# A change to a kernel

A Trainium2 kernel in Tile. Each change is traced through the code before it is run; then its result is given, and at the end why.

## The inputs

From the reference program:

~~~python
D_MODEL = 2048
BATCH = 1
SEQ = 256
DEPTH = 1
ATTN_WIDTH = D_MODEL // 2
CONV_WIDTH = D_MODEL - ATTN_WIDTH
HEAD_DIM = 128
N_HEADS = ATTN_WIDTH // HEAD_DIM
IN_COLS = 3 * ATTN_WIDTH + 2 * CONV_WIDTH
BLOCK = 256
TOP_BLOCKS = 3
Q_CHUNK = 16
CONV_K = 31
N_BUCKETS = 32
MAX_DISTANCE = 128
N_GROUPS = 4
EXPERTS_PER_GROUP = 8
N_EXPERTS = N_GROUPS * EXPERTS_PER_GROUP
EXPERT_TOP_K = 2
D_EXPERT = 256
PLE_DIM = 256
ALPHA = (2 * DEPTH) ** 0.25
BETA = (8 * DEPTH) ** -0.25
LN_EPS = 1e-5
kernel_name = "hymba_moba_conformer_hmoe_deepnorm"
_drawn_inputs = setup_inputs
def setup_inputs(seed: int = 0) -> dict:
    key = jax.random.key(seed)
    ks = jax.random.split(key, 24)
    f32 = jnp.float32
    nrm = lambda k, shape, s: jax.random.normal(k, shape, f32) * s
    return {
        "x": nrm(ks[0], (BATCH, SEQ, D_MODEL), 1.0),
        "p": nrm(ks[1], (DEPTH, BATCH, SEQ, PLE_DIM), 1.0),
        "w_in": nrm(ks[2], (DEPTH, D_MODEL, IN_COLS), D_MODEL ** -0.5),
        "conv_w": nrm(ks[3], (DEPTH, CONV_K, CONV_WIDTH), CONV_K ** -0.5),
        "conv_b": nrm(ks[4], (DEPTH, CONV_WIDTH), 0.02),
        "conv_ln_g": 1.0 + nrm(ks[5], (DEPTH, CONV_WIDTH), 0.02),
        "conv_ln_b": nrm(ks[6], (DEPTH, CONV_WIDTH), 0.02),
        "w_out": nrm(ks[7], (DEPTH, ATTN_WIDTH + CONV_WIDTH, D_MODEL), BETA * D_MODEL ** -0.5),
        "rel_bias": nrm(ks[8], (N_BUCKETS, N_HEADS), 0.5),
        "ln1_g": 1.0 + nrm(ks[9], (DEPTH, D_MODEL), 0.02),
        "ln1_b": nrm(ks[10], (DEPTH, D_MODEL), 0.02),
        "router_g_w": nrm(ks[11], (DEPTH, D_MODEL, N_GROUPS), D_MODEL ** -0.5),
        "router_g_b": nrm(ks[12], (DEPTH, N_GROUPS), 0.01),
        "router_e_w": nrm(ks[13], (DEPTH, D_MODEL, N_EXPERTS), D_MODEL ** -0.5),
        "router_e_b": nrm(ks[14], (DEPTH, N_EXPERTS), 0.01),
        "expert_w_gu": nrm(ks[15], (DEPTH, N_EXPERTS, D_MODEL, 2 * D_EXPERT), D_MODEL ** -0.5),
        "expert_w_down": nrm(ks[16], (DEPTH, N_EXPERTS, D_EXPERT, D_MODEL), BETA * D_EXPERT ** -0.5),
        "ln2_g": 1.0 + nrm(ks[17], (DEPTH, D_MODEL), 0.02),
        "ln2_b": nrm(ks[18], (DEPTH, D_MODEL), 0.02),
        "ple_w": nrm(ks[19], (DEPTH, PLE_DIM, D_MODEL), 0.5 * PLE_DIM ** -0.5),
        "ple_gate_w": nrm(ks[20], (DEPTH, D_MODEL, D_MODEL), D_MODEL ** -0.5),
    }
def setup_inputs(seed=0):
    import zlib
    import numpy as np
    out = dict(_drawn_inputs(seed))
    spreads = {}
    factors = {'conv_b': 3.532,
     'conv_ln_g': 6.003,
     'conv_ln_b': 5.896,
     'router_g_b': 6.491,
     'router_e_b': 5.383,
     'ln2_g': 2.909,
     'ln2_b': 2.928}
    for name, (base, spread) in spreads.items():
        noise = np.random.default_rng([zlib.crc32(name.encode()), seed]).standard_normal(out[name].shape)
        drawn = base * np.exp(spread * noise) if base else spread * noise
        out[name] = __import__('jax').numpy.asarray(drawn.astype(out[name].dtype))
    for name, factor in factors.items():
        out[name] = (out[name] * factor).astype(out[name].dtype)
    return out
~~~

## The kernel

This version passes the check below. Parts that the changes do not touch are left out, as marked.

~~~python
# ... lines 1 to 4 stand in the diff
from concourse import mybir
from concourse._compat import with_exitstack
F32 = mybir.dt.float32
F32R = mybir.dt.float32r
I32 = mybir.dt.int32
AF = mybir.ActivationFunctionType
ALU = mybir.AluOpType
AX = mybir.AxisListType
SP = mybir.EngineType.SP
P = 128
T = 256
NT = 2
D = 2048
KT = D // P
NH = 8
CT = 8
CONV_K = 31
NE = 32
EPG = 8
NG = 4
CH = 512
NCH = D // CH
NB = 32
EPS = 1e-5
# ... lines 29 to 43 stand in the diff
    me = NB // 2
    nf = np.maximum(n, me).astype(np.float32)
    large = me + (np.log(nf / np.float32(me)) / np.log(128 / me) * (NB - me)).astype(np.int32)
    large = np.minimum(large, NB - 1)
    return np.where(n < me, n, large)
def _constants():
    cols, where = [], {}
    def put(name, a):
# ... lines 52 to 56 left out
    put("ident", np.eye(P))
    put("ones", np.ones((P, P)))
    put("tri", (p[:, None] < p[None, :]).astype(np.float32))
    put("st64", (p[:, None] % 64 == np.arange(64)[None]).astype(np.float32))
    put("st32", (p[:, None] % 32 == np.arange(32)[None]).astype(np.float32))
    put("iota", np.tile(np.arange(P), (P, 1)))
    put("descg", np.tile(NG - np.arange(NG), (P, 1)))
    put("desce", np.tile(NE - np.arange(NE), (P, 1)))
    e = np.arange(NE)
    st = np.isin(e, STATIC)
    kmul = np.where(st, 0, NE)
    kadd = np.where(st, -1 - e, NE - 1 - e)
    put("kmul", np.tile(kmul, (P, 1)))
    put("kadd", np.tile(kadd, (P, 1)))
# ... lines 71 to 77 left out
    oh = np.zeros((NB + 1, 384), np.float32)
    oh[_t5_bucket(dist), i] = (dist >= 0)
    oh[NB] = dist < 0
# ... lines 81 to 84 left out
_SMALLS = (("convw", CT * CONV_K), ("convb", CT), ("clng", CT), ("clnb", CT), ("relb", NH),
           ("rw", KT * 36), ("rb", 36), ("g1c", KT), ("b1c", KT), ("pT", 2 * T))
_SW, _o = {}, 0
for _n, _s in _SMALLS:
    _SW[_n] = (_o, _s)
    _o += _s
_SN = _o
_SE = _SW["rw"][0]
_RN = _SW["pT"][0] - _SE
@with_exitstack
def tile_trunk(ctx, tc, xT, x, smalls, consts, win_m, win_v, wout, lnrows,
               gu, dn, plew, wgate, out):
    nc = tc.nc
    PE, ACT, DVE, POOL = nc.tensor, nc.scalar, nc.vector, nc.gpsimd
    @contextmanager
    def later(off):
        p = tc.cur_priority
# ... lines 102 to 107 stand in the diff
    dram = ctx.enter_context(tc.tile_pool(name="dram", bufs=1, space=bass.MemoryType.DRAM))
    wsp = ctx.enter_context(tc.tile_pool(name="ws", bufs=WSB))
    rp = ctx.enter_context(tc.tile_pool(name="rp", bufs=1, side="right"))
    NC1 = _CE
    cst = base.tile([P, NC1], F32, name="cst")
    z = [base.tile([P, D], F32, name=f"z{t}") for t in range(NT)]
    epsc = base.tile([P, 1], F32, name="epsc")
    DVE.memset(epsc, EPS)
    stM, stA, stB = ExitStack(), ExitStack(), ExitStack()
    mp = stM.enter_context(tc.tile_pool(name="mp", bufs=1, side="right"))
    ap = stA.enter_context(tc.tile_pool(name="ap", bufs=1))
    cst2 = ap.tile([P, _CONST.shape[1] - NC1], F32, name="cst2")
    sml = ap.tile([P, _SE], F32, name="sml")
    def C(name):
        o, n = _CW[name]
        return cst[:, o:o + n] if o < NC1 else cst2[:, o - NC1:o - NC1 + n]
# ... lines 124 to 126 left out
    def pst(shape, name, tag):
        return ps.tile(shape, F32, tag=tag, bufs={"g": 4, "d": 2, "x": 2}[tag], name=name)
    def load(src, name):
        t = ringp.tile([P, D], F32, tag="ring", name=name)
        nc.sync.dma_start(t, src)
        return t
    def split(src, h, l):
        ACT.copy(h, src)
        DVE.tensor_tensor(l, src, h.bitcast(F32), op=ALU.subtract)
    def wsplit(src, name):
        h = wsp.tile([P, CH], F32R, tag="wh", name=f"{name}h")
        l = wsp.tile([P, CH], F32R, tag="wl", name=f"{name}l")
        split(src, h, l)
        return h, l
    def mm3(o, lh, ll, rh, rl, start, stop):
        PE.matmul(o, lh, rh, start=start, stop=False)
        PE.matmul(o, lh, rl, start=False, stop=False)
        PE.matmul(o, ll, rh, start=False, stop=stop)
    def rstd_of(var, r, tmp):
        ACT.activation(r, var, AF.Sqrt, bias=epsc, scale=1.0)
        DVE.reciprocal(r, r)
        DVE.tensor_scalar(tmp, var, EPS, None, op0=ALU.add)
        DVE.tensor_tensor(tmp, tmp, r, op=ALU.mult)
        DVE.tensor_tensor(tmp, tmp, r, op=ALU.mult)
        DVE.tensor_scalar(tmp, tmp, -0.5, 1.5, op0=ALU.mult, op1=ALU.add)
        DVE.tensor_tensor(r, r, tmp, op=ALU.mult)
    wa0 = load(win_m[24], "wa0")
    xstage = [ringp.tile([P, D], F32, tag="ring", name=f"xT{i}") for i in range(2)]
# ... lines 155 to 230 left out
    def conv_norm():
# ... lines 232 to 244 left out
        for c in range(CT):
            DVE.tensor_tensor(yall[:, c], yall[:, c], crs, op=ALU.mult)
            cs = ap.tile([P, T], F32, tag="sg", bufs=2, name=f"cs{c}")
# ... lines 248 to 250 left out
    for h in range(NH):
# ... lines 252 to 259 left out
        qT = ap.tile([P, T], F32, tag="qT", bufs=2, name=f"qT{h}")
        kT = ap.tile([P, T], F32, tag="kT", bufs=2, name=f"kT{h}")
        ACT.copy(qT, pq)
        ACT.copy(kT, pk)
        s = pst([P, CH], f"s{h}", "x")
        PE.matmul(s[:, 0:P], qT[:, 0:P], kT[:, 0:P], start=True, stop=True)
        PE.matmul(s[:, P:P + T], qT[:, P:T], kT, start=True, stop=True)
        pr = ap.tile([P, 3 * P], F32, tag="pr", bufs=2, name=f"pr{h}")
        DVE.scalar_tensor_tensor(pr[:, 0:P], s[:, 0:P], SCALE, biasn[:, h, P:T], op0=ALU.mult, op1=ALU.add)
        DVE.scalar_tensor_tensor(pr[:, P:], s[:, P:P + T], SCALE, biasn[:, h], op0=ALU.mult, op1=ALU.add)
        nm = ap.tile([P, 2], F32, tag="nm", bufs=2, name=f"nm{h}")
        DVE.tensor_reduce(nm[:, 0:1], pr[:, 0:P], axis=AX.X, op=ALU.max, negate=True)
        DVE.tensor_reduce(nm[:, 1:2], pr[:, P:], axis=AX.X, op=ALU.max, negate=True)
# ... lines 273 to 279 stand in the diff
        tp = pst([P, CH], f"tp{h}", "x")
        for i in range(3):
            PE.transpose(tp[:, i * P:(i + 1) * P], pr[:, i * P:(i + 1) * P], C("ident"))
        pt = ap.tile([P, 3 * P], F32, tag="pt", bufs=2, name=f"pt{h}")
        ACT.copy(pt, tp[:, :3 * P])
        av = pst([P, CH], f"av{h}", "d")[:, :T]
        hs = slice(h * P, (h + 1) * P)
        PE.matmul(av, v[0][:, hs], pt[:, 0:T], start=True, stop=False)
# ... lines 288 to 293 stand in the diff
        o, n = _SW[name]
        return rw[:, o - _SE:o - _SE + n]
    lng = bp.tile([P, D], F32, name="lng")
    lnb = bp.tile([P, D], F32, name="lnb")
    st1 = [bp.tile([P, NCH, 6], F32, name=f"st1{t}") for t in range(NT)]
    def stats(zt, st, c):
        DVE.bn_stats(st[:, c], zt[:, c * CH:(c + 1) * CH])
    def router_setup():
# ... lines 302 to 312 stand in the diff
        gbp = pst([P, 2, 36], "gbp", "x")
        PE.matmul(gbp[:, 0], C("ones"), gbs[:, 0], start=True, stop=True)
        PE.matmul(gbp[:, 1], C("ones"), gbs[:, 1], start=True, stop=False)
        PE.matmul(gbp[:, 1], C("ones")[0:1], R_("rb")[0:1], start=False, stop=True)
        gb = bp.tile([P, 2, 36], F32, name="gb")
        ACT.copy(gb, gbp)
        return gW, gb
    lgp = pst([P, CH], "lgp", "g")[:, :T]
    for c in range(NCH):
        o = [pst([P, CH], f"po{c}{t}", "g") for t in range(NT)]
        for gi, g in enumerate((2, 3, 0, 1)):
            w = load(wout[c, g], f"wo{c}{g}")
            for k in range(4):
                kt = g * 4 + k
                wh, wl = wsplit(w[:, k * CH:(k + 1) * CH], f"wso{c}{kt}")
                for t in range(NT):
                    ts_ = slice(t * P, (t + 1) * P)
                    mm3(o[t], mixh[kt][:, ts_], mixl[kt][:, ts_], wh, wl,
                        gi == 0 and k == 0, gi == 3 and k == 3)
        if c == 0:
            gW, gb = router_setup()
        zT = bp.tile([P, 4, T], F32, tag="zT", bufs=2, name=f"zT{c}")
        for t in range(NT):
            cs = slice(c * CH, (c + 1) * CH)
            DVE.scalar_tensor_tensor(z[t][:, cs], z[t][:, cs], ALPHA, o[t], op0=ALU.mult, op1=ALU.add)
            stats(z[t], st1[t], c)
            tp = pst([P, 4, P], f"zp{t}{c}", "x")
            for k in range(4):
                kt = c * 4 + k
                PE.transpose(tp[:, k], z[t][:, kt * P:(kt + 1) * P], C("ident"))
            ACT.copy(zT[:, :, t * P:(t + 1) * P], tp)
        for k in range(4):
            kt = c * 4 + k
# ... lines 346 to 515 stand in the diff
            gs = [gu[i, g] for g in range(4)]
            ds_ = [dn[i, k] for k in range(2)]
        else:
            e = nc.values_load(order[0:1, i:i + 1], engines=[SP], min_val=0, max_val=NE - 1,
                               skip_runtime_bounds_check_because="an expert's index from a permutation")
            gs = [gu[bass.ds(e, 1), g].rearrange("o p f -> (o p) f") for g in range(4)]
            ds_ = [dn[bass.ds(e, 1), k].rearrange("o p f -> (o p) f") for k in range(2)]
        return f"{kind[0]}{i}", gs, ds_
    def activate(nat, w, name):
        at = rp.tile([P, T], F32, tag="at", bufs=2, name=f"at{name}")
# ... lines 526 to 578 stand in the diff
                    poss[:, t, r0:r0 + G].unsqueeze(2).to_broadcast([P, G, M]), op=ALU.is_equal)
                if G > 1:
                    DVE.tensor_copy(S[:, t, b, P:W], S[:, t, b, :W - P].bitcast(F32))
                DVE.tensor_tensor(
                    Sw[:, t].rearrange("p (g m) -> p g m", g=G),
                    S[:, t, b, :P].bitcast(F32).rearrange("p (g m) -> p g m", g=G),
                    combs[:, t, r0:r0 + G].unsqueeze(2).to_broadcast([P, G, M]), op=ALU.mult)
# ... lines 586 to 595 stand in the diff
                kt = q * 2 + k
                i = 0
                for t in range(NT):
                    for hx in (hh, hl):
                        PE.matmul(xp[:, k].rearrange("p (b s) -> p b s", b=2),
# ... lines 601 to 614 stand in the diff
        st = {128: None, 64: "st64", 32: "st32"}[M]
        srcs = [sources(("rank", r0 + e)) for e in range(G)]
        folds = []
        for e in range(G):
            _, gs, _ = srcs[e]
            s0 = b * P + e * M
            pg = pst([P, CH], f"pg{name}{e}", "g")
            for g in range(4):
                gp = load(gs[g], f"gu{name}{e}{g}")
                for k in range(4):
                    kt = g * 4 + k
                    j = kt % G
                    PE.matmul(pg[j * M:(j + 1) * M], XT[kt // 2][:, kt % 2, s0:s0 + M],
                              gp[:, k * CH:(k + 1) * CH],
                              start=kt < G, stop=kt >= KT - G, tile_position=(0, j * M) if G > 1 else None)
                yield
# ... lines 631 to 641 left out
        at = activate(nat, w, name)
        tp = pst([P, 2, P], f"atp{name}", "x")
# ... lines 644 to 660 left out
        for e in range(G):
            _, _, ds_ = srcs[e]
            dp = [load(ds_[k], f"dn{name}{e}{k}") for k in range(2)]
            for q in range(4 // G):
# ... lines 665 to 671 left out
                for n in range(q * G, (q + 1) * G):
                    j = (n + e) % G
                    js = slice(j * M, (j + 1) * M)
                    split(dps[js], Yh[n][js], Yl[n][js])
            yield
            yield
        for n in range(NCH):
            for t in range(NT):
                o = pst([P, CH], f"so{name}{n}{t}", "x")
                ts_ = slice(t * P, (t + 1) * P)
                sct = tabs[n % G]
                PE.matmul(o, sct[:, ts_], Yh[n], start=True, stop=False)
                PE.matmul(o, sct[:, ts_], Yl[n], start=False, stop=True)
                zs = z[t][:, n * CH:(n + 1) * CH]
                DVE.tensor_tensor(zs, zs, o, op=ALU.add)
                if done:
                    done(t, n)
    st2 = [rp.tile([P, NCH, 6], F32, name=f"st2{t}") for t in range(NT)]
# ... lines 690 to 697 stand in the diff
            if i + 1 < len(PAIRS):
# ... lines 699 to 707 stand in the diff
                next(s0)
                m += 1
                for _ in range((n + 1) * 6 // 16 - n * 6 // 16):
                    next(s1)
                    m += 1
                if m >= DENSE_EVERY:
                    m -= DENSE_EVERY
                    next(sd, None)
            for _ in s1:
                pass
            for _ in s0:
                m += 1
                if m >= DENSE_EVERY:
                    m -= DENSE_EVERY
                    next(sd, None)
        else:
            n = 0
            for st_ in (s0, s1):
                for _ in st_:
                    n += 1
                    if n % 4 == 2:
                        next(sd, None)
        for _ in sd:
# ... lines 731 to 758 stand in the diff
                for t in range(NT):
                    ts_ = slice(t * P, (t + 1) * P)
                    mm3(o[t], h2h[:, kt, ts_], h2l[:, kt, ts_], wh, wl, kt == 0, kt == KT - 1)
        for t in range(NT):
            sg = dp_.tile([P, CH], F32, tag="osg", bufs=4, name=f"osg{c}{t}")
            ACT.activation(sg, o[t], AF.Sigmoid)
            DVE.tensor_tensor(sg, sg, ple[t][:, cs], op=ALU.mult)
            DVE.tensor_tensor(sg, sg, z[t][:, cs], op=ALU.add)
            nc.sync.dma_start(out[t * P:(t + 1) * P, cs], sg)
def _layout(i):
# ... lines 769 to 773 left out
    d["xT"] = f(xx.T.reshape(2, 8, P, T).transpose(0, 2, 1, 3).reshape(2, P, D))
    d["x"] = f(xx)
    sm = np.zeros((P, _SN), np.float32)
# ... lines 777 to 817 left out
~~~

## The check

Each version is built for the chip and then run in the instruction-level simulator with its race detector on. The run must end, and the outputs must be finite and agree with the reference within bounds. A version can fail by a data race, a semaphore race, a deadlock, NaN or inf, wrong values, a read of memory that it has not written, or a refusal by the build. The simulator fills memory that was never written with NaN and refuses most reads of bytes that still belong to an earlier tile. Tile gives a tile its slot at its first write; tiles of one tag take their slots in the order in which the code first writes them, while other ready work may be reordered; a deadlock over slots is found when the kernel is built.

## Change 1, to the kernel above

~~~diff
--- before.py
+++ after.py
@@ -1,4 +1,5 @@
 from contextlib import ExitStack, contextmanager, nullcontext
+from itertools import chain
 import numpy as np
 import concourse.bass as bass
 import concourse.tile as tile
@@ -29,15 +30,15 @@
 ALPHA = 2.0 ** 0.25
 SCALE = P ** -0.5
 RING = 6
-STATIC = ()
-PAIRS = (((16, 32), (4, 128), 0), ((8, 64), (10, 64), 1), ((20, 32), (5, 128), 2),
-         ((12, 64), (14, 64), None), ((24, 32), (6, 128), 3), ((28, 32), (7, 128), None))
+STATIC = (0,)
+PAIRS = (((15, 32), (3, 128), 0), ((7, 64), (9, 64), 1), ((19, 32), (4, 128), 2),
+         ((11, 64), (13, 64), None), ((23, 32), (5, 128), None), ((27, 32), (6, 128), None))
+AFF_LATE = 0
 CONV_LATE = 600
 CNORM_AT, CNORM_LATE = 2, 300
 DENSE_EVERY = 4
 GATHER_LATE = 0
 EXP_AT = 4
-PLE_LATE = 0
 WSB = 3
 def _t5_bucket(n):
     n = np.maximum(n, 0)
@@ -102,6 +103,21 @@
         tc.cur_priority = p + off
         yield
         tc.cur_priority = p
+    @contextmanager
+    def in_order():
+        traced = nc.cur_bb.bb.instructions
+        mark = traced[-1]
+        yield
+        start = next(k for k in reversed(range(len(traced))) if traced[k] is mark) + 1
+        prev = {}
+        for i in traced[start:]:
+            if i.engine in (PE.engine, ACT.engine, DVE.engine):
+                if i.engine in prev:
+                    tc.add_manual_dep(
+                        i, prev[i.engine].name,
+                        mybir.DependencyInfo(mybir.DependencyClass.NoSync, mybir.DependencyReason.DATA),
+                        reason="in_order")
+                prev[i.engine] = i
     base = ctx.enter_context(tc.tile_pool(name="base", bufs=1))
     ringp = ctx.enter_context(tc.tile_pool(name="ring", bufs=RING))
     ps = ctx.enter_context(tc.tile_pool(name="ps", bufs=1, space=bass.MemoryType.PSUM))
@@ -273,7 +289,7 @@
         sm = ap.tile([P, 2], F32, tag="sm", bufs=2, name=f"sm{h}")
         with tc.issue_after(last_silu.ins) if h >= EXP_AT else nullcontext():
             ACT.activation(pr[:, 0:P], pr[:, 0:P], AF.Exp, bias=nm[:, 0:1], accum_out=sm[:, 0:1])
-            ACT.activation(pr[:, P:], pr[:, P:], AF.Exp, bias=nm[:, 1:2], accum_out=sm[:, 1:2])
+            last_exp = ACT.activation(pr[:, P:], pr[:, P:], AF.Exp, bias=nm[:, 1:2], accum_out=sm[:, 1:2])
         DVE.reciprocal(sm, sm)
         DVE.tensor_scalar(pr[:, 0:P], pr[:, 0:P], sm[:, 0:1], None, op0=ALU.mult)
         DVE.tensor_scalar(pr[:, P:], pr[:, P:], sm[:, 1:2], None, op0=ALU.mult)
@@ -288,6 +304,10 @@
         PE.matmul(av[:, P:], v[1][:, hs], pt[:, T:], start=False, stop=True)
         split(av, mixh[h], mixl[h])
     stA.close()
+    dum = rp.tile([P, 1], F32, name="dum")
+    with tc.issue_after(last_exp.ins):
+        ACT.activation(dum, epsc, AF.Sqrt)
+    sp = ctx.enter_context(tc.tile_pool(name="sp", bufs=1))
     bp = stB.enter_context(tc.tile_pool(name="bp", bufs=1))
     rw = bp.tile([P, _RN], F32, name="rw")
     def R_(name):
@@ -302,11 +322,14 @@
         nc.sync.dma_start(rw, smalls[:, _SE:_SE + _RN])
         nc.sync.dma_start(lng, lnrows[0:1].to_broadcast([P, D]))
         nc.sync.dma_start(lnb, lnrows[1:2].to_broadcast([P, D]))
+        ACT.mul(lng, lng, ALPHA)
+        ACT.mul(lnb, lnb, ALPHA)
         rw3 = R_("rw").rearrange("p (k n) -> p k n", k=KT)
-        gW = bp.tile([P, KT, 36], F32, name="gW")
-        bW = bp.tile([P, KT, 36], F32, name="bW")
+        gW = rw3
+        bW = bp.tile([P, 4, T], F32, tag="zT", bufs=2, name="bW")
+        bW = bW.rearrange("p k t -> p (k t)")[:, :KT * 36].rearrange("p (k n) -> p k n", k=KT)
+        DVE.tensor_tensor(bW, rw3, R_("b1c").unsqueeze(2).to_broadcast([P, KT, 36]), op=ALU.mult)
         DVE.tensor_tensor(gW, rw3, R_("g1c").unsqueeze(2).to_broadcast([P, KT, 36]), op=ALU.mult)
-        DVE.tensor_tensor(bW, rw3, R_("b1c").unsqueeze(2).to_broadcast([P, KT, 36]), op=ALU.mult)
         gbs = bp.tile([P, 2, 36], F32, name="gbs")
         DVE.tensor_reduce(gbs[:, 0], gW.rearrange("p k n -> p n k"), axis=AX.X, op=ALU.add)
         DVE.tensor_reduce(gbs[:, 1], bW.rearrange("p k n -> p n k"), axis=AX.X, op=ALU.add)
@@ -346,170 +369,63 @@
             PE.matmul(lgp[:36], gW[:, kt], zT[:, k], start=kt == 0, stop=kt == KT - 1)
     stM.close()
     hp = ctx.enter_context(tc.tile_pool(name="hp", bufs=1, side="right"))
-    def norm_stats(st, pool, name):
-        mv = pool.tile([P, 2], F32, name=f"mv{name}")
-        DVE.bn_aggr(mv, st)
-        r = pool.tile([P, 1], F32, name=f"r{name}")
-        tmp = pool.tile([P, 1], F32, name=f"rt{name}")
-        rstd_of(mv[:, 1:2], r, tmp)
-        return mv, r
+    def norm_stats(sts, pool, name):
+        mv = pool.tile([P, NT, 2], F32, name=f"mv{name}")
+        for t in range(NT):
+            DVE.bn_aggr(mv[:, t], sts[t])
+        r = pool.tile([P, NT], F32, name=f"r{name}")
+        tmp = pool.tile([P, NT], F32, name=f"rt{name}")
+        rstd_of(mv[:, :, 1], r, tmp)
+        nmr = pool.tile([P, NT], F32, name=f"nmr{name}")
+        DVE.scalar_tensor_tensor(nmr, mv[:, :, 0], -1.0, r, op0=ALU.mult, op1=ALU.mult)
+        return [(mv[:, t, 0:1], r[:, t:t + 1], nmr[:, t:t + 1]) for t in range(NT)]
     def transposed(zt, t, c, Th, Tl, name):
         tp = pst([P, 4, P], f"tr{name}{t}{c}", "x")
         for k in range(4):
             kt = c * 4 + k
             PE.transpose(tp[:, k], zt[:, kt * P:(kt + 1) * P], C("ident"))
         split(tp, Th[:, c * 4:c * 4 + 4, t * P:(t + 1) * P], Tl[:, c * 4:c * 4 + 4, t * P:(t + 1) * P])
-    mvr = [norm_stats(st1[t], bp, f"n1{t}") for t in range(NT)]
     hTh = hp.tile([P, KT, T], F32R, name="hTh")
     hTl = hp.tile([P, KT, T], F32R, name="hTl")
-    hh = [hp.tile([P, D], F32R, name=f"hh{t}") for t in range(NT)]
-    hl = [hp.tile([P, D], F32R, name=f"hl{t}") for t in range(NT)]
+    stH = ExitStack()
+    hhp = stH.enter_context(tc.tile_pool(name="hhp", bufs=1, side="right"))
+    hh = [hhp.tile([P, D], F32R, name=f"hh{t}") for t in range(NT)]
+    hl = [hhp.tile([P, D], F32R, name=f"hl{t}") for t in range(NT)]
     gbc = rp.tile([P, 2, KT], F32, name="gbc")
     DVE.tensor_copy(gbc[:, 0], R_("g1c"))
     DVE.tensor_copy(gbc[:, 1], R_("b1c"))
     def first_norm(c):
         cs = slice(c * CH, (c + 1) * CH)
         for t in range(NT):
-            mv, r = mvr[t]
-            DVE.tensor_scalar(z[t][:, cs], z[t][:, cs], mv[:, 0:1], r, op0=ALU.subtract, op1=ALU.mult)
-            split(z[t][:, cs], hh[t][:, cs], hl[t][:, cs])
+            ACT.activation(z[t][:, cs], z[t][:, cs], AF.Identity, bias=mvr[t][2], scale=mvr[t][1])
+    def turn(c):
+        return [pst([P, 2, T], f"trh{c}{j}", "x") for j in range(2)]
+    def turn_one(tp, c, j):
+        for k in range(2):
+            kt = c * 4 + j * 2 + k
+            for t in range(NT):
+                PE.transpose(tp[j][:, k, t * P:(t + 1) * P], z[t][:, kt * P:(kt + 1) * P], C("ident"))
+    def affine_one(tp, tmp, c, j, k, eng):
+        kt = c * 4 + j * 2 + k
+        g_, b_ = gbc[:, 0, kt:kt + 1], gbc[:, 1, kt:kt + 1]
+        if eng is DVE:
+            DVE.tensor_scalar(tmp[:, j * 2 + k], tp[j][:, k], g_, b_, op0=ALU.mult, op1=ALU.add)
+        else:
+            ACT.activation(tmp[:, j * 2 + k], tp[j][:, k], AF.Identity, bias=b_, scale=g_)
+    def first_split(c, t, eng=None):
+        cs = slice(c * CH, (c + 1) * CH)
+        if eng is DVE:
+            DVE.tensor_copy(hh[t][:, cs], z[t][:, cs])
+        else:
+            ACT.copy(hh[t][:, cs], z[t][:, cs])
+        DVE.tensor_tensor(hl[t][:, cs], z[t][:, cs], hh[t][:, cs].bitcast(F32), op=ALU.subtract)
     def first_affine(c):
         cs = slice(c * CH, (c + 1) * CH)
         for t in range(NT):
             DVE.tensor_tensor(z[t][:, cs], z[t][:, cs], lng[:, cs], op=ALU.mult)
             DVE.tensor_tensor(z[t][:, cs], z[t][:, cs], lnb[:, cs], op=ALU.add)
-            transposed(z[t], t, c, hTh, hTl, "h")
-            ACT.mul(z[t][:, cs], z[t][:, cs], ALPHA)
-    def behind(ins):
-        return tc.issue_after(ins.ins)
-    lgT = bp.tile([36, T], F32, name="lgT")
-    ACT.copy(lgT, lgp[:36])
-    lps = pst([P, NT, 36], "lps", "d")
-    for t in range(NT):
-        PE.transpose(lps[:, t], lgT[:, t * P:(t + 1) * P], C("ident")[:36, :36])
-    lg = bp.tile([P, NT, 36], F32, name="lg")
-    nmu = bp.tile([P, NT], F32, name="nmu")
-    for t in range(NT):
-        mv, r = mvr[t]
-        DVE.tensor_scalar(nmu[:, t:t + 1], mv[:, 0:1], -1.0, None, op0=ALU.mult)
-        DVE.scalar_tensor_tensor(lg[:, t], gb[:, 0], nmu[:, t:t + 1], lps[:, t], op0=ALU.mult, op1=ALU.add)
-        DVE.scalar_tensor_tensor(lg[:, t], lg[:, t], r, gb[:, 1], op0=ALU.mult, op1=ALU.add)
-    G_ = lg[:, :, 0:NG]
-    E_ = lg[:, :, NG:]
-    def rt(name, n, pool=None):
-        return (pool or bp).tile([P, NT, n], F32, name=name)
-    def bc(a, n):
-        return a.to_broadcast([P, NT, n])
-    def cb(name, n):
-        return C(name).unsqueeze(1).to_broadcast([P, NT, n])
-    def first_max(src, desc, n, name):
-        m = rt(f"{name}m", 1)
-        DVE.tensor_reduce(m, src, axis=AX.X, op=ALU.max)
-        q = rt(f"{name}q", n)
-        DVE.tensor_tensor(q, src, bc(m, n), op=ALU.is_equal)
-        DVE.tensor_tensor(q, q, cb(desc, n), op=ALU.mult)
-        mq = rt(f"{name}mq", 1)
-        DVE.tensor_reduce(mq, q, axis=AX.X, op=ALU.max)
-        oh = rt(f"{name}oh", n)
-        DVE.tensor_tensor(oh, q, bc(mq, n), op=ALU.is_equal)
-        return m, oh
-    gm, goh = first_max(G_, "descg", NG, "g")
-    gd = rt("gd", NG)
-    DVE.tensor_tensor(gd, G_, bc(gm, NG), op=ALU.subtract)
-    ACT.activation(gd, gd, AF.Exp)
-    pg_ = rt("pg_", 1)
-    DVE.tensor_reduce(pg_, gd, axis=AX.X, op=ALU.add)
-    gmask = rt("gmask", NG)
-    DVE.tensor_scalar(gmask, goh, -1.0, 1e30, op0=ALU.add, op1=ALU.mult)
-    el = rt("el", NE)
-    for t in range(NT):
-        DVE.tensor_tensor(el[:, t].rearrange("p (g e) -> p g e", g=NG),
-                          E_[:, t].rearrange("p (g e) -> p g e", g=NG),
-                          gmask[:, t].unsqueeze(2).to_broadcast([P, NG, EPG]), op=ALU.add)
-    m1, oh1 = first_max(el, "desce", NE, "e")
-    el2 = rt("el2", NE)
-    DVE.tensor_scalar(el2, oh1, -2e30, None, op0=ALU.mult)
-    DVE.tensor_tensor(el2, el2, el, op=ALU.add)
-    m2, oh2 = first_max(el2, "desce", NE, "f")
-    rr = rt("rr", 1)
-    DVE.tensor_tensor(rr, m2, m1, op=ALU.subtract)
-    ACT.activation(rr, rr, AF.Exp)
-    den = rt("den", 1)
-    DVE.tensor_scalar(den, rr, 1.0, None, op0=ALU.add)
-    DVE.tensor_tensor(den, den, pg_, op=ALU.mult)
-    c1 = rt("c1", 1)
-    DVE.reciprocal(c1, den)
-    c2 = rt("c2", 1)
-    DVE.tensor_tensor(c2, c1, rr, op=ALU.mult)
-    Aas = rt("Aas", NE)
-    aas = DVE.tensor_tensor(Aas, oh1, oh2, op=ALU.add)
-    comb = rt("comb", NE, rp)
-    cmb2 = rt("cmb2", NE)
-    DVE.tensor_tensor(comb, oh1, bc(c1, NE), op=ALU.mult)
-    DVE.tensor_tensor(cmb2, oh2, bc(c2, NE), op=ALU.mult)
-    DVE.tensor_tensor(comb, comb, cmb2, op=ALU.add)
-    cnt = pst([P, CH], "cnt", "d")
-    PE.matmul(cnt[:, 0:NE], C("ones"), Aas[:, 0], start=True, stop=False)
-    PE.matmul(cnt[:, 0:NE], C("ones"), Aas[:, 1], start=False, stop=True)
-    PE.matmul(cnt[:NE, 64:65], Aas[:, 0], C("ones")[:, 0:1], start=True, stop=False)
-    PE.matmul(cnt[:NE, 64:65], Aas[:, 1], C("ones")[:, 0:1], start=False, stop=True)
-    pos = pst([P, NT, NE], "pos", "d")
-    PE.matmul(pos[:, 0], C("tri"), Aas[:, 0], start=True, stop=True)
-    PE.matmul(pos[:, 1], C("ones"), Aas[:, 0], start=True, stop=False)
-    PE.matmul(pos[:, 1], C("tri"), Aas[:, 1], start=False, stop=True)
-    krow = bp.tile([NE, NE], F32, name="krow")
-    DVE.tensor_tensor(krow, cnt[:NE, 0:NE], C("kmul")[:NE], op=ALU.mult)
-    DVE.tensor_tensor(krow, krow, C("kadd")[:NE], op=ALU.add)
-    kcol = bp.tile([NE, 1], F32, name="kcol")
-    DVE.tensor_scalar(kcol, cnt[:NE, 64:65], C("kmulc")[:NE], C("kaddc")[:NE], op0=ALU.mult, op1=ALU.add)
-    kgt = bp.tile([NE, NE], F32, name="kgt")
-    DVE.tensor_scalar(kgt, krow, kcol, None, op0=ALU.is_gt)
-    rank = bp.tile([NE, 1], F32, name="rank")
-    DVE.tensor_reduce(rank, kgt, axis=AX.X, op=ALU.add)
-    perm = bp.tile([NE, NE], F32, name="perm")
-    DVE.tensor_scalar(perm, C("iota")[:NE, :NE], rank, None, op0=ALU.is_equal)
-    ordp = pst([P, CH], "ordp", "d")
-    PE.matmul(ordp[0:1, 0:NE], C("ecol")[:NE], perm, start=True, stop=True)
     order = rp.tile([1, NE], I32, name="order")
-    odi = DVE.tensor_copy(order, ordp[0:1, 0:NE])
-    pm = rt("pm", NE)
-    DVE.tensor_scalar(pm, pos, 1.0, None, op0=ALU.add)
-    DVE.tensor_tensor(pm, pm, Aas, op=ALU.mult)
-    DVE.tensor_scalar(pm, pm, -1.0, None, op0=ALU.add)
-    tps = pst([P, CH], "tps", "d")
-    for t in range(NT):
-        PE.transpose(tps[:NE, t * P:(t + 1) * P], pm[:, t], C("ident"))
-        PE.transpose(tps[:NE, T + t * P:T + (t + 1) * P], comb[:, t], C("ident"))
-    tsb = bp.tile([NE, 2 * T], F32, name="tsb")
-    ACT.copy(tsb, tps[:NE])
-    srt = pst([P, 2, NT, NE], "srt", "d")
-    for i in range(2):
-        for t in range(NT):
-            PE.matmul(srt[:, i, t], tsb[:, i * T + t * P:i * T + (t + 1) * P], perm, start=True, stop=True)
-    sc = rp.tile([P, 2, NT, NE], F32, name="sc")
-    DVE.tensor_copy(sc, srt)
-    poss = sc[:, 0]
-    combs = sc[:, 1]
-    with behind(aas):
-        first_norm(0)
-    with behind(odi):
-        for c in range(1, NCH):
-            first_norm(c)
-    pT = bp.tile([P, 2, T], F32, name="pT")
-    o_ = _SW["pT"][0]
-    pdr = dram.tile([NT, P, D], F32, name="pdr")
-    with later(PLE_LATE):
-        pw = [load(plew[k], f"pw{k}") for k in range(2)]
-        nc.sync.dma_start(pT, smalls[:, o_:o_ + 2 * T].rearrange("p (k t) -> p k t", k=2))
-        for t in range(NT):
-            for c in range(NCH):
-                cs = slice(c * CH, (c + 1) * CH)
-                pl = pst([P, CH], f"pl{c}{t}", "g")
-                for k in range(2):
-                    PE.matmul(pl, pT[:, k, t * P:(t + 1) * P], pw[k][:, cs], start=k == 0, stop=k == 1)
-                ple = bp.tile([P, CH], F32, tag="ple", bufs=3, name=f"ple{t}{c}")
-                ACT.copy(ple, pl)
-                nc.gpsimd.dma_start(pdr[t, :, cs], ple)
+    comb = rp.tile([P, NT, NE], F32, name="comb")
     def sources(src):
         kind, i = src
         if kind == "static":
@@ -526,53 +442,200 @@
         ACT.activation(at, nat[:, :T], AF.Silu)
         DVE.scalar_tensor_tensor(at, at, w, nat[:, T:], op0=ALU.mult, op1=ALU.mult)
         return at
-    def dense(src, cw_):
-        name, gs, ds_ = sources(src)
-        F = [pst([P, CH], f"F{name}_{t}", "g") for t in range(NT)]
-        for g in range(4):
-            gp = load(gs[g], f"gu{name}{g}")
-            for k in range(4):
-                kt = g * 4 + k
-                wh, wl = wsplit(gp[:, k * CH:(k + 1) * CH], f"wsg{name}{kt}")
+    class Dense:
+        def __init__(self, src, cw_):
+            self.cw_ = cw_
+            self.name, self.gs, self.ds_ = sources(src)
+            self.gp, self.ws = {}, {}
+            self.at = 0
+        def fetch(self, g):
+            self.gp[g] = load(self.gs[g], f"gu{self.name}{g}")
+        def fetch_down(self):
+            self.dp = [load(self.ds_[k], f"dn{self.name}{k}") for k in range(2)]
+        def prep(self, kt):
+            if kt // 4 not in self.gp:
+                self.fetch(kt // 4)
+            k = kt % 4
+            self.ws[kt] = wsplit(self.gp[kt // 4][:, k * CH:(k + 1) * CH], f"wsg{self.name}{kt}")
+        def mm(self, kt):
+            if kt == 0:
+                self.F = [pst([P, CH], f"F{self.name}_{t}", "g") for t in range(NT)]
+            wh, wl = self.ws.pop(kt)
+            for t in range(NT):
+                ts_ = slice(t * P, (t + 1) * P)
+                mm3(self.F[t], hTh[:, kt, ts_], hTl[:, kt, ts_], wh, wl, kt == 0, kt == KT - 1)
+            self.at = kt + 1
+        def steps(self):
+            while self.at < KT:
+                kt = self.at
+                if kt not in self.ws:
+                    self.prep(kt)
+                self.mm(kt)
+                if self.at % 4 == 0:
+                    yield
+            yield from self.down()
+        def down(self):
+            name = self.name
+            ah = rp.tile([P, 2, T], F32R, tag="dah", name=f"dah{name}")
+            al = rp.tile([P, 2, T], F32R, tag="dal", name=f"dal{name}")
+            for t in range(NT):
+                at = activate(self.F[t], self.cw_(t), f"{name}{t}")
+                tp = pst([P, 2, P], f"dtp{name}{t}", "x")
+                for k in range(2):
+                    PE.transpose(tp[:, k], at[:, k * P:(k + 1) * P], C("ident"))
+                split(tp, ah[:, :, t * P:(t + 1) * P], al[:, :, t * P:(t + 1) * P])
+            if not hasattr(self, "dp"):
+                self.fetch_down()
+            dp = self.dp
+            for n in range(NCH):
+                cs = slice(n * CH, (n + 1) * CH)
+                o = [pst([P, CH], f"do{name}{n}{t}", "g") for t in range(NT)]
+                for k in range(2):
+                    wh, wl = wsplit(dp[k][:, cs], f"wsd{name}{n}{k}")
+                    for t in range(NT):
+                        ts_ = slice(t * P, (t + 1) * P)
+                        mm3(o[t], ah[:, k, ts_], al[:, k, ts_], wh, wl, k == 0, k == 1)
                 for t in range(NT):
-                    ts_ = slice(t * P, (t + 1) * P)
-                    mm3(F[t], hTh[:, kt, ts_], hTl[:, kt, ts_], wh, wl, kt == 0, kt == KT - 1)
+                    DVE.tensor_tensor(z[t][:, cs], z[t][:, cs], o[t], op=ALU.add)
+                if n == 1:
+                    yield
             yield
-        ah = rp.tile([P, 2, T], F32R, tag="dah", name=f"dah{name}")
-        al = rp.tile([P, 2, T], F32R, tag="dal", name=f"dal{name}")
-        for t in range(NT):
-            at = activate(F[t], cw_(t), f"{name}{t}")
-            tp = pst([P, 2, P], f"dtp{name}{t}", "x")
-            for k in range(2):
-                PE.transpose(tp[:, k], at[:, k * P:(k + 1) * P], C("ident"))
-            split(tp, ah[:, :, t * P:(t + 1) * P], al[:, :, t * P:(t + 1) * P])
-        dp = [load(ds_[k], f"dn{name}{k}") for k in range(2)]
-        for n in range(NCH):
-            cs = slice(n * CH, (n + 1) * CH)
-            o = [pst([P, CH], f"do{name}{n}{t}", "g") for t in range(NT)]
-            for k in range(2):
-                wh, wl = wsplit(dp[k][:, cs], f"wsd{name}{n}{k}")
-                for t in range(NT):
-                    ts_ = slice(t * P, (t + 1) * P)
-                    mm3(o[t], ah[:, k, ts_], al[:, k, ts_], wh, wl, k == 0, k == 1)
-            for t in range(NT):
-                DVE.tensor_tensor(z[t][:, cs], z[t][:, cs], o[t], op=ALU.add)
-            if n == 1:
-                yield
-        yield
-    for c in range(NCH):
-        first_affine(c)
-    stB.close()
-    stC = ExitStack()
-    cp = stC.enter_context(tc.tile_pool(name="cp", bufs=1))
-    def gather(blocks, name):
-        S = cp.tile([P, NT, 2, 224], F32R, tag="S", bufs=1, name=f"S{name}")
-        info = []
+    def rt(name, n):
+        return bp.tile([P, NT, n], F32, name=name)
+    def bc(a, n):
+        return a.to_broadcast([P, NT, n])
+    def cb(name, n):
+        return C(name).unsqueeze(1).to_broadcast([P, NT, n])
+    def first_max(src, desc, n, name):
+        m = rt(f"{name}m", 1)
+        DVE.tensor_reduce(m, src, axis=AX.X, op=ALU.max)
+        q = rt(f"{name}q", n)
+        DVE.tensor_tensor(q, src, bc(m, n), op=ALU.is_equal)
+        DVE.tensor_tensor(q, q, cb(desc, n), op=ALU.mult)
+        mq = rt(f"{name}mq", 1)
+        DVE.tensor_reduce(mq, q, axis=AX.X, op=ALU.max)
+        oh = rt(f"{name}oh", n)
+        DVE.tensor_tensor(oh, q, bc(mq, n), op=ALU.is_equal)
+        return m, oh
+    lg = rt("lg", 36)
+    G_ = lg[:, :, 0:NG]
+    E_ = lg[:, :, NG:]
+    gd, pg_, gmask, el, el2 = rt("gd", NG), rt("pg_", 1), rt("gmask", NG), rt("el", NE), rt("el2", NE)
+    rr, den, c1, c2, Aas, cmb2, pm = (rt(n, w) for n, w in (
+        ("rr", 1), ("den", 1), ("c1", 1), ("c2", 1), ("Aas", NE), ("cmb2", NE), ("pm", NE)))
+    perm = bp.tile([NE, NE], F32, name="perm")
+    sc = rp.tile([P, 2, NT, NE], F32, name="sc")
+    poss = sc[:, 0]
+    combs = sc[:, 1]
+    def routing():
+        lps = pst([P, NT, 36], "lps", "d")
+        for t in range(NT):
+            PE.transpose(lps[:, t], lgT[:, t * P:(t + 1) * P], C("ident")[:36, :36])
+        yield
+        for t in range(NT):
+            mu, r, _ = mvr[t]
+            nmu = bp.tile([P, 1], F32, name=f"nmu{t}")
+            DVE.tensor_scalar(nmu, mu, -1.0, None, op0=ALU.mult)
+            DVE.scalar_tensor_tensor(lg[:, t], gb[:, 0], nmu, lps[:, t], op0=ALU.mult, op1=ALU.add)
+            DVE.scalar_tensor_tensor(lg[:, t], lg[:, t], r, gb[:, 1], op0=ALU.mult, op1=ALU.add)
+        gm, goh = first_max(G_, "descg", NG, "g")
+        DVE.tensor_scalar(gmask, goh, -1.0, 1e30, op0=ALU.add, op1=ALU.mult)
+        for t in range(NT):
+            DVE.tensor_tensor(el[:, t].rearrange("p (g e) -> p g e", g=NG),
+                              E_[:, t].rearrange("p (g e) -> p g e", g=NG),
+                              gmask[:, t].unsqueeze(2).to_broadcast([P, NG, EPG]), op=ALU.add)
+        DVE.tensor_tensor(gd, G_, bc(gm, NG), op=ALU.subtract)
+        yield
+        m1, oh1 = first_max(el, "desce", NE, "e")
+        yield
+        DVE.tensor_scalar(el2, oh1, -2e30, None, op0=ALU.mult)
+        DVE.tensor_tensor(el2, el2, el, op=ALU.add)
+        m2, oh2 = first_max(el2, "desce", NE, "f")
+        DVE.tensor_tensor(Aas, oh1, oh2, op=ALU.add)
+        DVE.tensor_tensor(rr, m2, m1, op=ALU.subtract)
+        cnt = pst([P, CH], "cnt", "d")
+        PE.matmul(cnt[:, 0:NE], C("ones"), Aas[:, 0], start=True, stop=False)
+        PE.matmul(cnt[:, 0:NE], C("ones"), Aas[:, 1], start=False, stop=True)
+        PE.matmul(cnt[:NE, 64:65], Aas[:, 0], C("ones")[:, 0:1], start=True, stop=False)
+        PE.matmul(cnt[:NE, 64:65], Aas[:, 1], C("ones")[:, 0:1], start=False, stop=True)
+        pos = pst([P, NT, NE], "pos", "d")
+        PE.matmul(pos[:, 0], C("tri"), Aas[:, 0], start=True, stop=True)
+        PE.matmul(pos[:, 1], C("ones"), Aas[:, 0], start=True, stop=False)
+        PE.matmul(pos[:, 1], C("tri"), Aas[:, 1], start=False, stop=True)
+        yield
+        ACT.activation(gd, gd, AF.Exp)
+        ACT.activation(rr, rr, AF.Exp)
+        yield
+        krow = bp.tile([NE, NE], F32, name="krow")
+        DVE.tensor_tensor(krow, cnt[:NE, 0:NE], C("kmul")[:NE], op=ALU.mult)
+        kcol = bp.tile([NE, 1], F32, name="kcol")
+        DVE.tensor_scalar(kcol, cnt[:NE, 64:65], C("kmulc")[:NE], C("kaddc")[:NE], op0=ALU.mult, op1=ALU.add)
+        DVE.tensor_tensor(krow, krow, C("kadd")[:NE], op=ALU.add)
+        kgt = bp.tile([NE, NE], F32, name="kgt")
+        DVE.tensor_scalar(kgt, krow, kcol, None, op0=ALU.is_gt)
+        rank = bp.tile([NE, 1], F32, name="rank")
+        DVE.tensor_reduce(rank, kgt, axis=AX.X, op=ALU.add)
+        DVE.tensor_scalar(perm, C("iota")[:NE, :NE], rank, None, op0=ALU.is_equal)
+        ordp = pst([P, CH], "ordp", "d")
+        PE.matmul(ordp[0:1, 0:NE], C("ecol")[:NE], perm, start=True, stop=True)
+        DVE.tensor_scalar(pm, pos, 1.0, None, op0=ALU.add)
+        DVE.tensor_tensor(pm, pm, Aas, op=ALU.mult)
+        DVE.tensor_scalar(pm, pm, -1.0, None, op0=ALU.add)
+        DVE.tensor_copy(order, ordp[0:1, 0:NE])
+        yield
+        DVE.tensor_reduce(pg_, gd, axis=AX.X, op=ALU.add)
+        DVE.tensor_scalar(den, rr, 1.0, None, op0=ALU.add)
+        DVE.tensor_tensor(den, den, pg_, op=ALU.mult)
+        DVE.reciprocal(c1, den)
+        DVE.tensor_tensor(c2, c1, rr, op=ALU.mult)
+        DVE.tensor_tensor(comb, oh1, bc(c1, NE), op=ALU.mult)
+        DVE.tensor_tensor(cmb2, oh2, bc(c2, NE), op=ALU.mult)
+        DVE.tensor_tensor(comb, comb, cmb2, op=ALU.add)
+        tps = pst([P, CH], "tps", "d")
+        for t in range(NT):
+            PE.transpose(tps[:NE, t * P:(t + 1) * P], pm[:, t], C("ident"))
+            PE.transpose(tps[:NE, T + t * P:T + (t + 1) * P], comb[:, t], C("ident"))
+        yield
+        tsb = bp.tile([36, 2 * T], F32, tag="lgT", name="tsb")[:NE]
+        ACT.copy(tsb, tps[:NE])
+        srt = pst([P, 2, NT, NE], "srt", "d")
+        for i in range(2):
+            for t in range(NT):
+                PE.matmul(srt[:, i, t], tsb[:, i * T + t * P:i * T + (t + 1) * P], perm, start=True, stop=True)
+        yield
+        DVE.tensor_copy(sc, srt)
+        yield
+    class Hidden:
+        def __init__(self, c):
+            self.c = c
+        def norm(self):
+            first_norm(self.c)
+        def turn(self):
+            self.tp = turn(self.c)
+            for j in range(2):
+                turn_one(self.tp, self.c, j)
+        def affine(self, *on):
+            self.tmp = bp.tile([P, 4, T], F32, tag="zT", bufs=2, name=f"tmh{self.c}")
+            for i in range(4):
+                affine_one(self.tp, self.tmp, self.c, i // 2, i % 2, on[i])
+        def split(self):
+            for j in range(2):
+                kt = self.c * 4 + j * 2
+                split(self.tmp[:, 2 * j:2 * j + 2], hTh[:, kt:kt + 2], hTl[:, kt:kt + 2])
+    hid = [Hidden(c) for c in range(NCH)]
+    static = Dense(("static", STATIC[0]), lambda t: comb[:, t, STATIC[0]:STATIC[0] + 1])
+    for g in range(4):
+        static.fetch(g)
+    static.fetch_down()
+    for kt in range(WSB):
+        static.prep(kt)
+    def gather_steps(blocks, name, info, XT):
+        S = sp.tile([P, NT, 2, 224], F32R, tag="S", bufs=1, name=f"S{name}")
         for b, (r0, M) in enumerate(blocks):
             G = P // M
             W = (2 * G - 1) * M
             io = C("iota")[:, :M].unsqueeze(1).to_broadcast([P, G, M])
-            Sw = cp.tile([P, NT, P], F32, tag="Sw", name=f"Sw{name}{b}")
+            Sw = sp.tile([P, NT, P], F32, tag="Sw", name=f"Sw{name}{b}")
             for t in range(NT):
                 DVE.tensor_tensor(
                     S[:, t, b, :P].rearrange("p (g m) -> p g m", g=G), io,
@@ -586,10 +649,10 @@
             wp = pst([P, 2], f"wp{name}{b}", "x")
             for t in range(NT):
                 PE.matmul(wp[:, 0:1], Sw[:, t], C("ones")[:, 0:1], start=t == 0, stop=t == 1)
-            w = cp.tile([P, 1], F32, tag="w", bufs=4, name=f"w{name}{b}")
+            w = sp.tile([P, 1], F32, tag="w", bufs=4, name=f"w{name}{b}")
             ACT.copy(w, wp[:, 0:1])
             info.append((r0, M, w, S, f"{name}{b}"))
-        XT = []
+        yield
         for q in range(8):
             xp = pst([P, 2, T], f"xp{name}{q}", "x")
             for k in range(2):
@@ -601,14 +664,76 @@
                                   hx[t][:, kt * P:(kt + 1) * P], S[:, t, :, :P],
                                   start=i == 0, stop=i == 3)
                         i += 1
-            xs = cp.tile([P, 2, T], F32, tag="XT", bufs=10, name=f"XT{name}{q}")
+            xs = sp.tile([P, 2, T], F32, tag="XT", bufs=10, name=f"XT{name}{q}")
             kt = 2 * q
             ACT.activation(xs[:, 0], xp[:, 0], AF.Identity, bias=gbc[:, 1, kt:kt + 1], scale=gbc[:, 0, kt:kt + 1])
             kt += 1
             DVE.tensor_scalar(xs[:, 1], xp[:, 1], gbc[:, 0, kt:kt + 1], gbc[:, 1, kt:kt + 1],
                               op0=ALU.mult, op1=ALU.add)
             XT.append(xs)
+            yield
+    def gather(blocks, name):
+        info, XT = [], []
+        for _ in gather_steps(blocks, name, info, XT):
+            pass
         return info, XT
+    first = ([], [])
+    G0 = gather_steps(PAIRS[0][:2], "p0", *first)
+    R = routing()
+    with in_order():
+        lgT = bp.tile([36, 2 * T], F32, tag="lgT", name="lgT")[:, :T]
+        ACT.copy(lgT, lgp[:36])
+        mvr = norm_stats(st1, bp, "n1")
+        next(R)
+        hid[0].norm()
+        hid[0].turn()
+        next(R)
+        hid[0].affine(ACT, ACT, ACT, DVE)
+        next(R)
+        hid[0].split()
+        hid[1].norm()
+        static.mm(0)
+        static.mm(1)
+        next(R)
+        hid[1].turn()
+        next(R)
+        static.prep(3)
+        static.mm(2)
+        hid[1].affine(ACT, DVE, ACT, DVE)
+        next(R)
+        static.mm(3)
+        hid[1].split()
+        static.prep(4)
+        next(R)
+        static.prep(5)
+        static.mm(4)
+        next(R)
+        static.mm(5)
+        static.prep(6)
+        next(R)
+        hid[2].norm()
+        static.prep(7)
+        hid[3].norm()
+        static.mm(6)
+        static.mm(7)
+        for c in range(NCH):
+            for t in range(NT):
+                first_split(c, t)
+        next(G0)
+        hid[2].turn()
+        for q in range(8):
+            next(G0)
+        hid[2].affine(ACT, DVE, ACT, DVE)
+        hid[2].split()
+        hid[3].turn()
+        hid[3].affine(ACT, DVE, ACT, DVE)
+        hid[3].split()
+    with later(AFF_LATE):
+        for c in range(NCH):
+            first_affine(c)
+    stB.close()
+    stC = ExitStack()
+    cp = stC.enter_context(tc.tile_pool(name="cp", bufs=1))
     def block(info, XT, b, before_down=None, done=None):
         r0, M, w, S, name = info
         G = P // M
@@ -690,8 +815,24 @@
     def done(t, c):
         stats(z[t], st2[t], c)
     def dense_rank(r):
-        return dense(("rank", r), lambda t: combs[:, t, r:r + 1])
-    nxt = [gather(PAIRS[0][:2], "p0")]
+        return Dense(("rank", r), lambda t: combs[:, t, r:r + 1]).steps()
+    ple = []
+    def embedding(pool):
+        pT = pool.tile([P, 2, T], F32, name="pT")
+        o_ = _SW["pT"][0]
+        nc.sync.dma_start(pT, smalls[:, o_:o_ + 2 * T].rearrange("p (k t) -> p k t", k=2))
+        pw = [load(plew[k], f"pw{k}") for k in range(2)]
+        ple.extend(pool.tile([P, D], F32, name=f"ple{t}") for t in range(NT))
+        yield
+        for c in range(NCH):
+            cs = slice(c * CH, (c + 1) * CH)
+            for t in range(NT):
+                pl = pst([P, CH], f"pl{c}{t}", "g")
+                for k in range(2):
+                    PE.matmul(pl, pT[:, k, t * P:(t + 1) * P], pw[k][:, cs], start=k == 0, stop=k == 1)
+                ACT.copy(ple[t][:, cs], pl)
+            yield
+    nxt = [first]
     for i, (b0, b1, side) in enumerate(PAIRS):
         info, XT = nxt[0]
         def ahead():
@@ -699,9 +840,16 @@
                 with later(GATHER_LATE):
                     nxt[0] = gather(PAIRS[i + 1][:2], f"p{i + 1}")
         last = done if i == len(PAIRS) - 1 else None
+        if last:
+            stH.close()
+            gp_ = ctx.enter_context(tc.tile_pool(name="gp", bufs=1, side="right"))
+            sd = embedding(gp_)
         s0 = block(info[0], XT, 0, ahead if b0[1] == 32 else None, last if b0[1] == 32 else None)
         s1 = block(info[1], XT, 1, None if b0[1] == 32 else ahead, None if b0[1] == 32 else last)
-        sd = dense_rank(side) if side is not None else iter(())
+        if not last:
+            sd = dense_rank(side) if side is not None else iter(())
+            if i == 0:
+                sd = chain(static.steps(), sd)
         if b0[1] == 32:
             m = 0
             for n in range(16):
@@ -731,28 +879,24 @@
             pass
     stC.close()
     dp_ = ctx.enter_context(tc.tile_pool(name="dp", bufs=1))
-    g2 = dp_.tile([P, D], F32, name="g2")
+    g2 = gp_.tile([P, D], F32, name="g2")
     b2 = dp_.tile([P, D], F32, name="b2")
     nc.sync.dma_start(g2, lnrows[2:3].to_broadcast([P, D]))
     nc.sync.dma_start(b2, lnrows[3:4].to_broadcast([P, D]))
     h2h, h2l = hTh, hTl
-    mvr = [norm_stats(st2[t], dp_, f"n2{t}") for t in range(NT)]
+    mvr = norm_stats(st2, dp_, "n2")
     for c in range(NCH):
         for t in range(NT):
-            mv, r = mvr[t]
+            mu, r, _ = mvr[t]
             cs = slice(c * CH, (c + 1) * CH)
-            DVE.scalar_tensor_tensor(z[t][:, cs], z[t][:, cs], mv[:, 0:1], g2[:, cs], op0=ALU.subtract, op1=ALU.mult)
+            DVE.scalar_tensor_tensor(z[t][:, cs], z[t][:, cs], mu, g2[:, cs], op0=ALU.subtract, op1=ALU.mult)
             DVE.scalar_tensor_tensor(z[t][:, cs], z[t][:, cs], r, b2[:, cs], op0=ALU.mult, op1=ALU.add)
             transposed(z[t], t, c, h2h, h2l, "H")
-    ple = [dp_.tile([P, D], F32, name=f"plr{t}") for t in range(NT)]
     for c in range(NCH):
         cs = slice(c * CH, (c + 1) * CH)
         o = [pst([P, CH], f"pe{c}{t}", "g") for t in range(NT)]
         for g in range(4):
             w = load(wgate[c, g], f"wg{c}{g}")
-            if c == 0 and g == 3:
-                for t in range(NT):
-                    nc.sync.dma_start(ple[t], pdr[t])
             for k in range(4):
                 kt = g * 4 + k
                 wh, wl = wsplit(w[:, k * CH:(k + 1) * CH], f"wse{c}{kt}")
~~~

### Trace

1. Hunks in order.
 - Import `chain`. `STATIC = (0,)`, new `PAIRS`, `AFF_LATE`; `PLE_LATE` goes.
 - `in_order()`: NoSync edges between successive PE, ACT and DVE instructions traced inside it.
 - `last_exp`, `dum`, and pool `sp` opened before `bp`.
 - `router_setup`: `lng`/`lnb` scaled by `ALPHA`; `gW` is `rw3` in place; `bW` lives in tag `zT`.
 - `norm_stats` takes both token tiles. `hh`/`hl` move to `hhp`. New `turn`, `turn_one`, `affine_one`, `first_split`; `first_affine` loses transposes and the ALPHA multiply.
 - Inline routing becomes generator `routing()`; `dense` becomes class `Dense`; class `Hidden`; the static expert is prefetched.
 - `gather` becomes `gather_steps` with yields, tiles in `sp`.
 - The `in_order` block interleaves routing, hidden chunks, static matmuls and gather p0.
 - The embedding goes to SBUF pool `gp`; `chain(static.steps(), sd)`; the tail uses `g2` in `gp_` and the new `mvr` tuples.

2. Router in place. `bW` is written from `rw3` first, then `gW` overwrites `rw3`. Both are DVE instructions on overlapping bytes, so Tile orders the read before the write. `R_("g1c")`, `R_("b1c")` and `R_("rb")` lie in other columns of `rw` and survive for `gbc` and `gbp`. `bW` needs 16*36 = 576 floats of 1024, which fits. Its last reader is the `gbs[:, 1]` reduce, traced before `zT` of chunk 0 or 1 needs the slot back.

3. ALPHA. Before, z = ALPHA*(n*g + b). Now `ACT.mul` scales `lng` and `lnb`, so n*(ALPHA*g) + ALPHA*b is the same. The unscaled affine for `hTh` comes from `gbc`, copied from `g1c`/`b1c`. Values agree.

4. Norm as an activation: scale r, bias -mu*r gives (z - mu)*r. `nmr` is `mv[:, :, 0] * -1 * r`, shape [P, 2]. `mv` is written by `bn_aggr(mv[:, t], sts[t])` for both t before `rstd_of`. Correct.

5. Tag `lgT`, one slot in `bp`. `lgT` is read by the two `lps` transposes in the first `next(R)`. `tsb` is written in a much later step, so the slot is free by then. The earlier read of `lgp[:36]` also frees its `g` bank; `g` then has `F` 2 of 4.

6. Tag `d`, two banks. Order of first writes: `lps`, `cnt`, `pos`, `ordp`, `tps`, `srt`.
 - `pos` needs a bank: `lps` is read by the `lg` instructions one yield earlier on DVE, so it frees.
 - `ordp` needs the bank of `cnt`, whose readers `krow` and `kcol` precede `perm`, which `ordp` waits for anyway.
 - `tps` takes the bank of `pos`, read by the first `pm` instruction before it.
 - `srt` takes the bank of `ordp`, read by `order`. No cycle under the new edges.

7. Tags `wh`/`wl`, three slots. `prep(0..2)` fill them before the block. Then mm0, mm1, prep3, mm2, mm3, prep4, prep5, mm4, mm5, prep6, prep7, mm6, mm7. At prep3 two slots are free; at prep5 all earlier tiles are consumed except 4. Live tiles never exceed three. mm4 reads `hTh` chunk 1, written by `hid[1].split()` traced earlier. Closed.

8. Tag `x` in the block, where `pst` gives `bufs` 2 and each `[P, 2, T]` tile is 2*256*4 = 2048 bytes, a whole bank.
 - First trip: `hid[0].turn()` writes `trh00` and `trh01`, filling both. `next(R)` takes no `x`. `hid[0].affine(ACT, ACT, ACT, DVE)` reads all four halves. Both free.
 - Second: `hid[1].turn()` fills both; the following `next(R)`, `prep(3)` and `mm(2)` take no `x`; `hid[1].affine` frees both.
 - `next(G0)` runs to its first yield: `wpp00` and `wpp01`, each read by `ACT.copy(w, wp[:, 0:1])` at once. Both free.
 - Third: `hid[2].turn()` fills both banks with `trh20` and `trh21`. Transposes into both are traced here.
 - Then `for q in range(8): next(G0)` traces `xp = pst([P, 2, T], f"xp{name}{q}", "x")` for q = 0 to 7, with nothing between that reads `trh2*`.
 - Only afterwards comes `hid[2].affine(ACT, DVE, ACT, DVE)`, the sole reader of `trh20` and `trh21`.

9. Could the scheduler hoist `hid[2].affine` above the gather and free the banks? Its inputs are ready after the transposes, and its `zT` slot (`tmh2`, taking that of `tmh0`) is free after `hid[0].split`. By data alone it could run early. The question is then what `in_order` records. It walks `traced[start:]` and for each PE, ACT or DVE instruction calls `tc.add_manual_dep(i, prev[i.engine].name, ...)`, chaining each engine in trace order. The whole sequence is inside one `with in_order():`, so affine falls under the chain.
 - ACT affine of `trh20` half 0 must follow the ACT `Identity` of `xs` for q = 7.
 - DVE affine of `trh20` half 1 must follow the DVE `tensor_scalar` of `xs` for q = 7.
 - Those follow the q = 0 pair on the same engines, which read `xp` of q = 0.
 - `xp` of q = 0 is written by PE matmuls that need a slot of tag `x`.
 - Both slots stay with `trh20`/`trh21` until their readers, the affines, are done.
 The loop closes: xp0 write → slot release → affine 2 → xs q7 → xs q0 → xp0 write. `g` and `d` banks do not serve tag `x`, so no other bank breaks it. No timing changes this.

10. Could the chain miss those instructions? `mark` is the last instruction traced before the block, found by identity scanning backwards, so all later ones are covered, including those traced within generators. If a NoSync edge adds no semaphore it still fixes order in scheduling, and slot allocation happens there. The cycle stands at build.

11. Remaining places. `hid[3].turn()` comes after `hid[2].affine`, which alone would be fine. The ring: four `gu` and two `dn` tiles fill 6 slots; `gp[0]` and `gp[1]` free after prep3 and prep7, leaving two for blocks while `chain(static.steps(), sd)` drains the rest. `sp` holds about 3584 + 1024 + 16 + 20480 bytes per partition beside `bp` and `hhp`; the total cannot be formed, as the width of `cst` and several `cp` tiles are in lines left out. `stH.close()` comes at the last pair, after the last gather has been traced. The tail's `mu, r, _` matches the new tuples.

12. Weighing: the values and other tags close by the lines quoted. The `x` cycle of steps 8 and 9 is certain on every schedule, and should be met while slots are handed out, before any simulation. A space refusal remains a small alternative. The expected failure is a deadlock over PSUM slots found by the build.

Verdict before the run: it deadlocks (chance of passing: 4 in 100).

### Result

The version deadlocked.

~~~text
DeadlockException: Deadlock detected!
Tile gup0002_4599 (needed by I-4600, InstDMACopy from kernel.py::147) is waiting for a slot of tag 'ring' of pool 'ring' (bufs=6); all of that tag's slots are held by dns00_4134, dns01_4136, gup0000_4587, gup0001_4593, gus02_4130, gus03_4132.
Tile wsgs011h_4645 (needed by I-4647, InstTensorCopy from kernel.py::150) is waiting for a slot of tag 'wh' of pool 'ws' (bufs=3); all of that tag's slots are held by wsgs010h_4635, wsgs08h_4615, wsgs09h_4625.
Tile xpp00_4425 (needed by I-4426, InstMatmult from kernel.py::663) is waiting for a slot of tag 'x' of pool 'ps' (bufs=2); all of that tag's slots are held by trh20_4415, trh21_4416.
Tile Sp1_5070 (needed by I-5072, InstTensorTensor from kernel.py::640) is waiting for a slot of tag 'S' of pool 'sp' (bufs=1); all of that tag's slots are held by Sp0_4392.
If the tiles on a line above must be live at the same time, raise bufs= for their tag or give some of them another tag.
  line 958, in kernel: with _tile.TileContext(nc) as tc:
~~~

## Trying a fix

Steps 8 and 9 found this fault. The message's x line names it: xpp00_4425 waits while trh20_4415 and trh21_4416 hold both banks. The wh line (wsgs08h_4615 to wsgs010h_4635), and likely the ring and S lines, follow from it. The affine must precede the gather loop.

~~~diff
--- before.py
+++ after.py
@@ -722,7 +722,7 @@
         next(G0)
         hid[2].turn()
+        hid[2].affine(ACT, DVE, ACT, DVE)
         for q in range(8):
             next(G0)
-        hid[2].affine(ACT, DVE, ACT, DVE)
         hid[2].split()
         hid[3].turn()
~~~

Both trh2 banks are now read before xpp00 needs one, and each later xp is read by its own two instructions. The tile tmh2 stays live over the loop, while tmh3 takes the other zT slot, free after the split of chunk 1. No tile is added. Open risks are the space total, which rests on left-out lines, and a ring or S wait later that the first cycle hid. Chance of passing: 82 in 100.

The patched version passed the check.

The run confirms that reading both `trh2` banks before the gather loop removes the deadlock, and that space and the other waits close; the patched version was not run on a chip. The patch cures the fault for the check. It gives up only the place of four affines: the chain now puts them ahead of p0's `xs` evacuations on ACT and DVE. The turn still precedes the loop, and no tile is added. The sentence before the diff that the affine must precede the gather loop is stricter than the fault: by the same reading of tag `x`, tracing `hid[2].turn()` after the loop as well, with the affine behind it, would break the cycle too.

## Why change 1 failed

A PSUM slot returns only when the last access of its tile, write or read, is done, and `in_order()` fixes the order of the PE, ACT and DVE instructions inside it by the trace. A tile's readers must therefore be traced before any work on the same engines that waits for its slot. The rule comes from `bufs`, from `tc.add_manual_dep` and from the build's message. Before the change no such chain existed, and `transposed` traced its `split` straight after the transposes.

On a chip. The build stops while the instructions are being ordered, so no program exists and nothing reaches a chip.

The trace in hindsight. Steps 8 and 9 decided it, and they hold. Step 10's doubt, whether NoSync edges bind slot allocation, is settled by the build's stop.

One detail in step 6 is false: "read by the `lg` instructions one yield earlier". The `lg` section and the `pos` section have the `m1, oh1` section between them, so it is two yields earlier; the bank is free all the same.

Step 11 left the space total open because of left-out lines. The patched version, which differs only in the place of one call, shows that it fits.

To carry over. When work is interleaved by hand under forced per-engine order, walk each tag, in PSUM or SBUF, in trace order and count live tiles. A tile keeps its slot until its last access, write or read, is done. The build deadlocks when every slot of a tag is held by a tile whose last reader is chained, directly or through other work, behind something that needs one more tile of that tag. A reader traced late is harmless where a slot is still free or where nothing that it depends on or is chained behind, directly or through other work, waits for that slot.
